# A change to a kernel

A Trainium2 kernel in Tile. Each change is traced through the code before it is run; then its result is given, and at the end why.

## The inputs

From the reference program:

~~~python
D_MODEL = 2048
BATCH = 1
SEQ = 256
DEPTH = 1
HEAD_DIM = 128
N_HEADS_DIFF = 6
N_HEADS_MOBA = 4
N_HEADS_DIL = 6
N_SELF_HEADS = N_HEADS_DIFF + N_HEADS_MOBA + N_HEADS_DIL
W_DIFF = N_HEADS_DIFF * HEAD_DIM
W_MOBA = N_HEADS_MOBA * HEAD_DIM
W_DIL = N_HEADS_DIL * HEAD_DIM
MIX_WIDTH = W_DIFF + W_MOBA + W_DIL
DIFF_QK_DIM = HEAD_DIM // 2
Q_BLOCK = 128
MOBA_BLOCK = 256
MOBA_TOPK = 3
MOBA_Q_CHUNK = 64
DIL_PAIRS = ((128, 1), (512, 4), (2048, 16))
DIL_BLOCK = 128
N_BUCKETS = 32
REL_MAX_DIST = 2048
N_MEM = 256
N_MEM_HEADS = 4
MEM_WIDTH = N_MEM_HEADS * HEAD_DIM
D_FF = 5632
CONV_WIDTH = 3
NORM_EPS = 1e-6
NEG_INF = -1e30
kernel_name = 'hybrid_diff_moba_dilated_trunk'
_drawn_inputs = setup_inputs
def setup_inputs(seed: int = 0) -> dict:
    key = jax.random.key(seed)
    ks = jax.random.split(key, 19)
    f32 = jnp.float32
    def w(k, shape, fan_in):
        return jax.random.normal(k, shape, f32) * fan_in ** -0.5
    def gain(k, shape):
        return 1.0 + 0.02 * jax.random.normal(k, shape, f32)
    return {
        'x': jax.random.normal(ks[0], (BATCH, SEQ, D_MODEL), f32),
        'mem': jax.random.normal(ks[1], (BATCH, N_MEM, D_MODEL), f32),
        'w_in': w(ks[2], (DEPTH, D_MODEL, 3 * MIX_WIDTH), D_MODEL),
        'w_out': w(ks[3], (DEPTH, MIX_WIDTH, D_MODEL), MIX_WIDTH),
        'g_mix': gain(ks[4], (DEPTH, D_MODEL)),
        'diff_lambda': 0.1 * jax.random.normal(ks[5], (DEPTH, 4, DIFF_QK_DIM), f32),
        'diff_subln': gain(ks[6], (DEPTH, HEAD_DIM)),
        'rel_bias_table': 0.3 * jax.random.normal(ks[7], (N_BUCKETS, N_SELF_HEADS), f32),
        'g_cross': gain(ks[8], (DEPTH, D_MODEL)),
        'g_mem': gain(ks[9], (DEPTH, D_MODEL)),
        'w_cq': w(ks[10], (DEPTH, D_MODEL, MEM_WIDTH), D_MODEL),
        'w_ckv': w(ks[11], (DEPTH, D_MODEL, 2 * MEM_WIDTH), D_MODEL),
        'w_co': w(ks[12], (DEPTH, MEM_WIDTH, D_MODEL), MEM_WIDTH),
        'g_ffn': gain(ks[13], (DEPTH, D_MODEL)),
        'w_up': w(ks[14], (DEPTH, D_MODEL, 2 * D_FF), D_MODEL),
        'conv_w': w(ks[15], (DEPTH, CONV_WIDTH, D_FF), CONV_WIDTH),
        'conv_b': 0.01 * jax.random.normal(ks[16], (DEPTH, D_FF), f32),
        'w_down': w(ks[17], (DEPTH, D_FF, D_MODEL), D_FF),
        'g_final': gain(ks[18], (D_MODEL,)),
    }
def setup_inputs(seed=0):
    import zlib
    import numpy as np
    out = dict(_drawn_inputs(seed))
    spreads = {}
    factors = {'g_mix': 3.32,
     'diff_subln': 5.417,
     'g_cross': 8.0,
     'g_mem': 8.0,
     'g_ffn': 4.043,
     'conv_b': 28.277,
     'g_final': 8.083}
    for name, (base, spread) in spreads.items():
        noise = np.random.default_rng([zlib.crc32(name.encode()), seed]).standard_normal(out[name].shape)
        drawn = base * np.exp(spread * noise) if base else spread * noise
        out[name] = __import__('jax').numpy.asarray(drawn.astype(out[name].dtype))
    for name, factor in factors.items():
        out[name] = (out[name] * factor).astype(out[name].dtype)
    return out
~~~

## The kernel

This version passes the check below.

~~~python
import math
from contextlib import ExitStack
import numpy as np
import concourse.bass as bass
import concourse.tile as tile
from concourse import mybir
from concourse.masks import make_identity
from concourse._compat import with_exitstack
F32 = mybir.dt.float32
F32R = mybir.dt.float32r
AF = mybir.ActivationFunctionType
ALU = mybir.AluOpType
AX = mybir.AxisListType
P = 128
D = 2048
S = 256
NT = 2
KD = D // P
HA, HB, HC = 6, 4, 6
NH = HA + HB + HC
DFF = 5632
KF = DFF // P
CW = 3
NMH = 4
MW = NMH * P
NBUCK = 32
EPS = 1e-6
NEG = -1.0e30
LAM_INIT = 0.8 - 0.6 * math.exp(-0.3 * 0)
HALF = 1024
NRAW = 4
NSPLIT = 5
LEAD = 4
NACC = 5
MIX, MEM, CROSS, FFN = range(4)
GCOLS = 128
BUCKET_AT = list(range(17)) + [22, 30, 40, 54, 73, 99, 134, 182, 246]
RL = 384
def bias_constants():
    dist = 255 - np.arange(RL)
    bucket = np.searchsorted(np.array(BUCKET_AT), np.maximum(dist, 0), side="right") - 1
    onehot = np.zeros((NBUCK, RL), np.float32)
    onehot[bucket, np.arange(RL)] = dist >= 0
    add = np.full((NH, RL), NEG, np.float32)
    add[: HA + HB, dist >= 0] = 0.0
    times = (dist <= 128).astype(int) + (dist % 4 == 0) + (dist % 16 == 0)
    seen = (dist >= 0) & (times > 0)
    add[HA + HB :, seen] = np.log(times[seen].astype(np.float64)).astype(np.float32)
    return onehot, add
@with_exitstack
def trunk(ctx, tc, x, mem, w_in, w_out, diff_lambda, rel_bias_table, w_cq, w_ckv, w_co, w_up, conv, w_down,
          g_final, onehot, biasadd, out):
    nc = tc.nc
    PE, DVE, ACT, POOL, SP = nc.tensor, nc.vector, nc.scalar, nc.gpsimd, nc.sync
    PSUM = bass.MemoryType.PSUM
    cst = ctx.enter_context(tc.tile_pool(name="cst", bufs=1))
    wpool = ctx.enter_context(tc.tile_pool(name="wpool", bufs=1))
    tmp = ctx.enter_context(tc.tile_pool(name="tmp", bufs=1))
    buf0 = ctx.enter_context(tc.tile_pool(name="buf0", bufs=1))
    psum = ctx.enter_context(tc.tile_pool(name="psum", bufs=1, space=PSUM))
    dram = ctx.enter_context(tc.tile_pool(name="dram", bufs=1, space=bass.MemoryType.DRAM))
    att_ctx = ExitStack()
    buf1 = att_ctx.enter_context(tc.tile_pool(name="buf1", bufs=1))
    head_ctx = ExitStack()
    pools = {"att": head_ctx.enter_context(tc.tile_pool(name="heads", bufs=1))}
    ctx.enter_context(tc.manual_schedule())
    def acc_tile():
        return psum.tile([P, 512], F32, tag="acc", name="acc", bufs=NACC)
    def at_tile():
        return psum.tile([P, 512], F32, tag="at", name="at", bufs=8 - NACC)
    turn = [0]
    def any_tile():
        turn[0] += 1
        return (acc_tile if turn[0] % 8 < NACC else at_tile)()
    def small(n, name, bufs=4):
        return tmp.tile([P, n], F32, tag=f"sm_{name}", name=name, bufs=bufs)
    class Piece:
        def __init__(self, srcs, mm, extra=None):
            self.srcs, self.mm, self.extra = srcs, mm, extra
            self.raw = None
            self.parts = [None, None]
    pieces = []
    def wsrc(w, row0, nk, col0, ncol):
        pitch = w.shape[-1]
        return bass.AP(tensor=w.tensor, offset=w.offset + row0 * pitch + col0,
                       ap=[[pitch, P], [P * pitch, nk], [1, ncol]])
    def new_raw(p):
        if p.raw is None:
            p.raw = wpool.tile([P, 2 * HALF], F32, tag="raw", name="raw", bufs=NRAW)
    def load(p):
        new_raw(p)
        at = 0
        for src in p.srcs:
            n = 1
            for _, c in src.ap[1:]:
                n *= c
            dst = p.raw[:, at:at + n]
            if len(src.ap) == 3:
                dst = dst.rearrange("p (k n) -> p k n", k=src.ap[1][1])
            SP.dma_start(dst, src)
            at += n
        assert at == 2 * HALF
    def load_half(p, h):
        new_raw(p)
        src = p.srcs[0]
        k = src.ap[1][1] // 2
        half = bass.AP(tensor=src.tensor, offset=src.offset + h * k * src.ap[1][0],
                       ap=[list(src.ap[0]), [src.ap[1][0], k], list(src.ap[2])])
        SP.dma_start(p.raw[:, h * HALF:(h + 1) * HALF].rearrange("p (k n) -> p k n", k=k), half)
    def split_hi(p, h):
        hi = wpool.tile([P, HALF], F32R, tag="hi", name="hi", bufs=NSPLIT)
        lo = wpool.tile([P, HALF], F32R, tag="lo", name="lo", bufs=NSPLIT)
        ACT.copy(hi, p.raw[:, h * HALF:(h + 1) * HALF])
        p.parts[h] = (hi, lo)
        if p.extra is not None and h == 0:
            p.extra[0]()
    def split_lo(p, h):
        hi, lo = p.parts[h]
        DVE.tensor_tensor(lo, p.raw[:, h * HALF:(h + 1) * HALF], hi.bitcast(F32), op=ALU.subtract)
        if p.extra is not None and h == 0:
            p.extra[1]()
    pre, post = {}, {}
    def before(i, f):
        pre.setdefault(i, []).append(f)
    def after(i, f):
        post.setdefault(i, []).append(f)
    def now():
        return 2 * len(pieces)
    cur = [0]
    xin = cst.tile([P, GCOLS + KD * S], F32, name="xin")
    gT = xin[:, :4 * KD + 1]
    subg = gT[:, 4 * KD:]
    xT = xin[:, GCOLS:].rearrange("p (k n) -> p k n", k=KD)
    mhalf = cst.tile([P, 1], F32, name="mhalf")
    POOL.memset(mhalf, -0.5)
    ones = cst.tile([P, 1], F32, name="ones")
    POOL.memset(ones, 1.0)
    ident = cst.tile([P, P], F32, name="ident")
    make_identity(nc, ident)
    def rstd_of(ss, n, width, r=None):
        ms = small(width, f"ms{width}")
        DVE.tensor_scalar(ms, ss, 1.0 / n, EPS, op0=ALU.mult, op1=ALU.add)
        if r is None:
            r = small(width, f"rstd{width}")
        POOL.tensor_tensor(r, ms, mhalf.to_broadcast([P, width]) if width > 1 else mhalf, op=ALU.pow)
        return r
    def high(src, g, dst, k):
        ACT.activation(dst()[:, k, :S], src, AF.Copy, scale=gT[:, g * KD + k:g * KD + k + 1])
    def low(src, g, dst, k):
        DVE.scalar_tensor_tensor(dst()[:, k, S:], src, gT[:, g * KD + k:g * KD + k + 1], dst()[:, k, :S].bitcast(F32),
                                 op0=ALU.mult, op1=ALU.subtract)
    def put(i, src, g, dst, k):
        for j in range(2):
            after(i, lambda j=j: high(src(k + j), g, dst, k + j))
            before(i + 1, lambda j=j: low(src(k + j), g, dst, k + j))
    def xblock(k):
        return xT[:, k, :]
    rcol, rrow = {}, {}
    squares = {}
    def square_part(i, key, c, src):
        st = {}
        def square():
            tag, bufs = ("v", 2) if key == "x" else ("sq", 1) if c else ("sqsum", 2)
            st["t"] = t = pools["att"].tile([P, NT, 512], F32, tag=tag, name="sq", bufs=bufs).rearrange("p t n -> p (t n)")
            if not c:
                squares[key] = t
            ACT.activation(t, src(), AF.Square)
        after(i, square)
        if c:
            before(i + 1, lambda: DVE.tensor_tensor(squares[key], squares[key], st["t"], op=ALU.add))
    def norm_factors(i, key):
        st = {}
        def fold():
            q = squares[key]
            for n in (2 * S, S):
                DVE.tensor_tensor(q[:, :n], q[:, :n], q[:, n:2 * n], op=ALU.add)
        def total():
            st["s"] = at_tile()
            for t in range(NT):
                PE.matmul(st["s"][:, t:t + 1], squares[key][:, t * P:(t + 1) * P], ones, start=True, stop=True)
        def column():
            rcol[key] = tmp.tile([P, 2], F32, name=f"rcol_{key}")
            rstd_of(st["s"][:, :2], D, 2, rcol[key])
        def turn():
            st["p"] = at_tile()
            for t in range(NT):
                PE.matmul(st["p"][:, t * P:(t + 1) * P], rcol[key][:, t:t + 1].to_broadcast([P, P]), ident,
                          start=True, stop=True)
        def row():
            rrow[key] = tmp.tile([P, S], F32, tag="rrow", name="rrow", bufs=2)
            ACT.copy(rrow[key], st["p"][:, :S])
        before(i, fold)
        after(i, total)
        before(i + 1, column)
        after(i + 2, turn)
        after(i + 3, row)
    def square_sum(src, acc, n=512):
        junk = tmp.tile([P, 512], mybir.dt.bfloat16, tag="junk", name="junk", bufs=1)
        ACT.activation(junk[:, :n], src, AF.Square, accum_out=acc)
    def sources(w, ks, col0, ncol):
        srcs, at = [], 0
        while at < len(ks):
            n = 1
            while at + n < len(ks) and ks[at + n] == ks[at] + n:
                n += 1
            srcs.append(wsrc(w, ks[at] * P, n, col0, ncol))
            at += n
        return srcs
    def wstat_chunk(w, col0, src, evac, korder=tuple(range(KD)), bank=acc_tile, wide=True):
        accs = [None] * 4
        last = len(korder) // 4 - 1
        def mm(pi):
            def f(p, h):
                hi, lo = (a.rearrange("p (k n) -> p k n", k=2) for a in p.parts[h])
                if pi == 0 and h == 0:
                    accs[:] = [bank() for _ in range(4)]
                def high(n, j):
                    i = 4 * pi + 2 * h + j
                    w, x = hi[:, j, n * P:(n + 1) * P], src()[:, korder[i], :]
                    if wide:
                        PE.matmul(accs[n], w, x, start=(i == 0), stop=False)
                    else:
                        PE.matmul(accs[n][:, :S], w, x[:, :S], start=(i == 0), stop=False)
                        PE.matmul(accs[n][:, :S], w, x[:, S:], start=False, stop=False)
                def low(n, j):
                    i = 4 * pi + 2 * h + j
                    PE.matmul(accs[n][:, :S], lo[:, j, n * P:(n + 1) * P], src()[:, korder[i], :S], start=False,
                              stop=(i == len(korder) - 1))
                if cur[0] <= 2:
                    for f in (high, low):
                        for j in range(2):
                            for n in range(4):
                                f(n, j)
                    return
                for n in range(4):
                    for j in range(2):
                        high(n, j)
                        low(n, j)
                    if pi == last and h == 1:
                        evac(n, accs[n])
            return f
        for pi in range(last + 1):
            pieces.append(Piece(sources(w, korder[4 * pi:4 * pi + 4], col0, 512), mm(pi)))
    def astat_chunk(w, col0, ncol, src, evac, korder):
        accs = [None] * NT
        nk = 2 * HALF // ncol
        nkh = nk // 2
        last = len(korder) // nk - 1
        def mm(pi):
            def f(p, h):
                hi, lo = (a.rearrange("p (k n) -> p k n", k=nkh) for a in p.parts[h])
                for t in range(NT):
                    if pi == 0 and h == 0:
                        accs[t] = acc_tile()
                    o = accs[t][:, :ncol]
                    for j in range(nkh):
                        i = nk * pi + nkh * h + j
                        k = korder[i]
                        xh = src()[:, k, t * P:(t + 1) * P]
                        xl = src()[:, k, S + t * P:S + (t + 1) * P]
                        PE.matmul(o, xh, hi[:, j, :], start=(i == 0), stop=False)
                        PE.matmul(o, xh, lo[:, j, :], start=False, stop=False)
                        PE.matmul(o, xl, hi[:, j, :], start=False, stop=(i == len(korder) - 1))
                    if pi == last and h == 1:
                        evac(t, o)
            return f
        for pi in range(last + 1):
            pieces.append(Piece(sources(w, korder[pi * nk:(pi + 1) * nk], col0, ncol), mm(pi)))
    def merge(a):
        t = tmp.tile([P, S], F32, tag="mg", name="mg", bufs=4)
        ACT.copy(t, a[:, S:])
        DVE.tensor_tensor(t, a[:, :S], t, op=ALU.add)
        return t
    def turned(a):
        return a.rearrange("p (t n) -> p t n", t=2)[:, :, ::-1]
    def merge_to(n, place, a, scale, key, wait=0, order=lambda a: a):
        m = merge(a)
        before(cur[0] + 1 + wait + n // 2,
               lambda: DVE.scalar_tensor_tensor(place(), order(m), scale, order(rrow[key]), op0=ALU.mult,
                                                op1=ALU.mult))
    def high_low(hi, lo, x, scale=1.0):
        ACT.activation(hi, x, AF.Copy, scale=scale)
        DVE.scalar_tensor_tensor(lo, x, scale, hi.bitcast(F32), op0=ALU.mult, op1=ALU.subtract)
    qT, kT, vN = {}, {}, {}
    hT = {}
    mixed = {}
    cross = {}
    lam = small(1, "lam", 1)
    bias_dram = dram.tile([NH, RL], F32, name="bias_dram")
    BT = {}
    def load_bias(h):
        BT[h] = pools["att"].tile([P, S], F32, tag="bias", name="bias", bufs=4)
        src = bass.AP(tensor=bias_dram.tensor, offset=bias_dram.offset + h * RL, ap=[[1, P], [1, S]])
        SP.dma_start(BT[h], src)
    def store_high(h, dst, o, scale=1.0):
        ACT.activation(dst[:, h, :S], o, AF.Copy, scale=scale)
    def store_low(h, dst, o, scale=1.0):
        DVE.scalar_tensor_tensor(dst[:, h, S:], o, scale, dst[:, h, :S].bitcast(F32), op0=ALU.mult,
                                 op1=ALU.subtract)
    SEG = (slice(0, P), slice(P, 3 * P))
    def products(out, a, b, first=True, last=True):
        for i, (u, w) in enumerate(((0, 0), (0, 1), (1, 0))):
            PE.matmul(out, a[u], b[w], start=first and i == 0, stop=last and i == 2)
    def spare(n):
        return mixed["t"][:, HA + 2 * (n % 2):HA + 2 * (n % 2) + 2, :]
    def parts_high(n, h):
        for j, x in enumerate((qT[h], kT[h])):
            o = P * (1 - j)
            ACT.copy(spare(n)[:, j, o:S], x[:, o:])
    def parts_low(n, h):
        for j, x in enumerate((qT[h], kT[h])):
            o = P * (1 - j)
            DVE.tensor_tensor(spare(n)[:, j, S + o:], x[:, o:], spare(n)[:, j, o:S].bitcast(F32),
                              op=ALU.subtract)
    def scores(n, h, lo=0, hi=P):
        sp = at_tile()
        PE.matmul(sp[:, SEG[0]], qT[h][lo:hi, :P], kT[h][lo:hi, :P], start=True, stop=True)
        w = spare(n)[lo:hi]
        products(sp[:, SEG[1]], [w[:, 0, u * S + P:(u + 1) * S] for u in range(2)],
                 [w[:, 1, u * S:(u + 1) * S] for u in range(2)])
        return sp
    def biased(sp, b, nm):
        s = pools["att"].tile([P, RL], F32, tag="s", name="s", bufs=3)
        m = small(2, "m")
        for t, bt in enumerate((b[:, P:], b)):
            DVE.tensor_tensor_reduce(out=s[:, SEG[t]], in0=sp[:, SEG[t]], in1=bt, scale=1.0, scalar=-3.0e38,
                                     op0=ALU.add, op1=ALU.max, accum_out=m[:, t:t + 1])
        DVE.tensor_scalar_mul(nm, m, -1.0)
        return s
    def exps(s, nm, l):
        for t in range(2):
            ACT.activation(s[:, SEG[t]], s[:, SEG[t]], AF.Exp, bias=nm[:, t:t + 1], accum_out=l[:, t:t + 1])
    def transposed(s):
        pt = at_tile()
        for j in range(3):
            PE.transpose(pt[:, j * P:(j + 1) * P], s[:, j * P:(j + 1) * P], ident)
        return pt
    def copied(pt):
        t = pools["att"].tile([P, RL], F32, tag="pt", name="pt", bufs=4)
        ACT.copy(t.rearrange("p (j n) -> p j n", j=3), pt[:, :3 * P].rearrange("p (j n) -> p j n", j=3)[:, :, ::-1])
        return t
    def set_in(st, key, f):
        st[key] = f()
    def plain_head(i, n, h, v, vcol, ipv=0):
        st = {}
        def softmax():
            st["nm"], st["l"] = small(2, "nm"), small(2, "l2")
            st["s"] = biased(st["sp"], BT[h], st["nm"])
        def normal():
            r = small(2, "r2")
            DVE.reciprocal(r, st["l"])
            for t in range(2):
                DVE.tensor_scalar_mul(st["s"][:, SEG[t]], st["s"][:, SEG[t]], r[:, t:t + 1])
        def pv():
            pt, vv = st["pt"], vN[v]
            st["o"] = o = at_tile()
            c = slice(vcol * P, (vcol + 1) * P)
            PE.matmul(o[:, :S], vv[:, 0, c], pt[:, :S], start=True, stop=False)
            PE.matmul(o[:, P:S], vv[:, 1, c], pt[:, S:3 * P], start=False, stop=True)
        after(i - 1, lambda: parts_high(n, h))
        before(i, lambda: parts_low(n, h))
        after(i, lambda: set_in(st, "sp", lambda: scores(n, h)))
        before(i + 1, softmax)
        after(i + 1, lambda: exps(st["s"], st["nm"], st["l"]))
        before(i + 2, normal)
        after(i + 3, lambda: set_in(st, "tp", lambda: transposed(st["s"])))
        after(i + 4, lambda: set_in(st, "pt", lambda: copied(st["tp"])))
        j = max(i + 5, ipv)
        after(j, pv)
        after(j + 1, lambda: store_high(h, mixed["t"], st["o"][:, :S]))
        before(j + 2, lambda: store_low(h, mixed["t"], st["o"][:, :S]))
    def diff_head(i, n, h, v, vcol):
        st = {}
        def score():
            st["sp"] = [scores(n, h, 64 * c, 64 * c + 64) for c in range(2)]
        def softmax():
            st["nm"], st["l"] = small(4, "nm4"), small(4, "l4")
            st["s"] = [biased(st["sp"][c], BT[h], st["nm"][:, 2 * c:2 * c + 2]) for c in range(2)]
        def exp():
            for c in range(2):
                exps(st["s"][c], st["nm"][:, 2 * c:2 * c + 2], st["l"][:, 2 * c:2 * c + 2])
        def normal():
            r, rl = small(4, "r4"), small(2, "rl")
            DVE.reciprocal(r, st["l"])
            DVE.tensor_scalar_mul(rl, r[:, 2:], lam)
            s0, s1 = st["s"]
            for t in range(2):
                DVE.tensor_scalar_mul(s1[:, SEG[t]], s1[:, SEG[t]], rl[:, t:t + 1])
            for t in range(2):
                DVE.scalar_tensor_tensor(s0[:, SEG[t]], s0[:, SEG[t]], r[:, t:t + 1], s1[:, SEG[t]],
                                         op0=ALU.mult, op1=ALU.subtract)
        def pv():
            pt, vv = st["pt"], vN[v]
            st["o"] = o = at_tile()
            c = slice(vcol * P, (vcol + 1) * P)
            PE.matmul(o[:, :P], pt[:, :P], vv[:, 0, c], start=True, stop=True)
            PE.matmul(o[:, P:S], pt[:, P:S], vv[:, 0, c], start=True, stop=False)
            PE.matmul(o[:, P:S], pt[:, S:3 * P], vv[:, 1, c], start=False, stop=True)
        def square():
            st["ss"] = small(2, "ss2")
            for t in range(2):
                square_sum(st["o"][:, t * P:(t + 1) * P], st["ss"][:, t:t + 1], P)
        def factor():
            st["r"] = rstd_of(st["ss"], P, 2)
        def subnorm():
            st["on"] = pools["att"].tile([P, S], F32, tag="on", name="on", bufs=2)
            for t in range(2):
                DVE.tensor_scalar_mul(st["on"][:, t * P:(t + 1) * P], st["o"][:, t * P:(t + 1) * P],
                                      st["r"][:, t:t + 1])
        def turn():
            st["ot"] = at_tile()
            for t in range(2):
                PE.transpose(st["ot"][:, t * P:(t + 1) * P], st["on"][:, t * P:(t + 1) * P], ident)
        after(i - 1, lambda: parts_high(n, h))
        before(i, lambda: parts_low(n, h))
        after(i, score)
        before(i + 1, softmax)
        after(i + 1, exp)
        before(i + 2, normal)
        after(i + 3, lambda: set_in(st, "tp", lambda: transposed(st["s"][0])))
        after(i + 4, lambda: set_in(st, "pt", lambda: copied(st["tp"])))
        after(i + 5, pv)
        after(i + 6, square)
        before(i + 7, factor)
        before(i + 8, subnorm)
        after(i + 9, turn)
        after(i + 10, lambda: store_high(h, mixed["t"], st["ot"][:, :S], subg))
        before(i + 11, lambda: store_low(h, mixed["t"], st["ot"][:, :S], subg))
    def cross_head(i, h, ipv):
        st = {}
        def score():
            st["sp"] = sp = (acc_tile if h % 2 else at_tile)()
            q, k = qT["x", h], kT["x", h]
            for t in range(2):
                products(sp[:, t * S:(t + 1) * S], [q[:, u, t * P:(t + 1) * P] for u in range(2)],
                         [k[:, u, :] for u in range(2)])
        def maxima():
            m, st["nm"] = small(2, "m"), small(2, "nm")
            DVE.tensor_reduce(m, st["sp"].rearrange("p (t n) -> p t n", t=2), axis=AX.X, op=ALU.max)
            DVE.tensor_scalar_mul(st["nm"], m, -1.0)
        def exp():
            st["s"] = pools["att"].tile([P, 512], F32, tag="s", name="s", bufs=3)
            st["l"] = small(2, "l2")
            for t in range(2):
                sl = slice(t * S, (t + 1) * S)
                ACT.activation(st["s"][:, sl], st["sp"][:, sl], AF.Exp, bias=st["nm"][:, t:t + 1],
                               accum_out=st["l"][:, t:t + 1])
        def normal():
            r = small(2, "r2")
            DVE.reciprocal(r, st["l"])
            for t in range(2):
                sl = slice(t * S, (t + 1) * S)
                DVE.tensor_scalar_mul(st["s"][:, sl], st["s"][:, sl], r[:, t:t + 1])
        def turn():
            st["tp"] = (acc_tile if h % 2 else at_tile)()
            for t in range(2):
                for kb in range(2):
                    PE.transpose(st["tp"][:, (2 * kb + t) * P:(2 * kb + t + 1) * P],
                                 st["s"][:, (2 * t + kb) * P:(2 * t + kb + 1) * P], ident)
        pt = [lambda u=u: cross["t"][:, NMH + 2 * h + u, :] for u in range(2)]
        def low():
            DVE.tensor_tensor(pt[1](), st["tp"], pt[0]().bitcast(F32), op=ALU.subtract)
        def pv():
            vv = [cross["t"][:, 3 * NMH + 2 * u:3 * NMH + 2 * u + 2, h * P:(h + 1) * P] for u in range(2)]
            st["o"] = o = at_tile()
            for kb in range(2):
                products(o[:, :S], [x[:, kb, :] for x in vv], [x()[:, kb * S:(kb + 1) * S] for x in pt],
                         kb == 0, kb == 1)
            high_low(cross["t"][:, h, :S], cross["t"][:, h, S:], o[:, :S])
        after(i, score)
        before(i + 1, maxima)
        after(i + 1, exp)
        before(i + 2, normal)
        after(i + 2, turn)
        after(i + 3, lambda: ACT.copy(pt[0](), st["tp"]))
        before(i + 4, low)
        after(ipv, pv)
    def group(col0, nheads, h0, tag, qscale):
        def put(dst, h, scale):
            def f(n, a):
                dst[h] = t = pools["att"].tile([P, S], F32, tag="qk", name="qk", bufs=16)
                late = 6 if cur[0] < KD // 2 else 0
                if dst is qT:
                    merge_to(n, lambda: t.rearrange("p (t n) -> p t n", t=2), a, scale, "x", late, turned)
                else:
                    merge_to(n, lambda: t, a, scale, "x", late)
            return f
        puts = [put(qT, h0 + i, qscale) for i in range(nheads)] + [put(kT, h0 + i, 1.0) for i in range(nheads)]
        for c in range(2 * nheads // 4):
            wstat_chunk(w_in, col0 + c * 512, lambda: hT["h"], lambda n, a, c=c: puts[4 * c + n](n, a))
        vcol = col0 + 2 * nheads * P
        done = 0
        while done < nheads * P:
            ncol = min(512, nheads * P - done)
            key = (tag, done // 512)
            def evac(t, o, key=key, ncol=ncol):
                if t == 0:
                    vN[key] = pools["att"].tile([P, NT, 512], F32, tag="v", name="v", bufs=2)
                ACT.activation(vN[key][:, t, :ncol], o, AF.Copy, scale=rcol["x"][:, t:t + 1])
            astat_chunk(w_in, vcol + done, ncol, lambda: hT["h"], evac, list(range(KD)))
            done += ncol
    A0, B0, C0 = 0, 3 * HA * P, 3 * (HA + HB) * P
    group(A0, HA, 0, "A", 64 ** -0.5)
    startA = now()
    group(C0, HC, HA + HB, "C", P ** -0.5)
    startC = now()
    group(B0, HB, HA, "B", P ** -0.5)
    startB = now() - 8
    order = []
    for h in range(HA):
        i = startA + (0, 6, 11, 17, 22, 28)[h]
        order.append((i, h))
        diff_head(i, h, h, ("A", h // 4), h % 4)
    for j in range(HC):
        order.append((startC + 3 * j, HA + HB + j))
        plain_head(startC + 3 * j, HA + j, HA + HB + j, ("C", j // 4), j % 4)
    for j in range(HB):
        i = startB + (1, 3, 4, 6)[j]
        order.append((i, HA + j))
        plain_head(i, HA + HC + j, HA + j, ("B", 0), j, startB + 8)
    for i, h in order:
        after(i - 6, lambda h=h: load_bias(h))
    def add_out(c, wide=True):
        def evac(n, a):
            xk = xT[:, 4 * c + n, :]
            if wide:
                DVE.tensor_tensor(xk, a[:, S:], xk, op=ALU.add)
            DVE.tensor_tensor(xk, a[:, :S], xk, op=ALU.add)
        return evac
    def xpart(c):
        return xT[:, 4 * c:4 * c + 4, :].rearrange("p k n -> p (k n)")
    korder = list(range(HA)) + list(range(HA + HB, NH)) + list(range(HA, HA + HB))
    wstat_chunk(w_out, 0, lambda: mixed["t"], add_out(0), korder)
    memdone = now()
    for c in range(1, 4):
        wstat_chunk(w_out, c * 512, lambda: mixed["t"], add_out(c), korder)
    memx = {}
    def load_mem(i):
        memx[i] = pools["att"].tile([P, 4, S], F32, tag="mem", name="memx", bufs=1)
        SP.dma_start(memx[i], mem[:, 4 * i:4 * i + 4, :])
    def new_mem():
        hT["mem"] = buf0.tile([P, KD, 2 * S], F32R, tag="hT", name="hT")
    def open_cross():
        head_ctx.close()
        pools.update(att=att_ctx.enter_context(tc.tile_pool(name="cross", bufs=1)))
    after(memdone - 1, open_cross)
    after(memdone - 1, lambda: load_mem(0))
    before(memdone, new_mem)
    for i in range(4):
        at = memdone + 2 + 6 * i
        for c in range(2):
            put(at + c, lambda k, i=i: memx[i][:, k - 4 * i, :], MEM, lambda: hT["mem"], 4 * i + 2 * c)
        square_part(at + 1, "mem", i, lambda i=i: memx[i].rearrange("p k n -> p (k n)"))
        if i:
            after(at - 3, lambda i=i: load_mem(i))
    startX = now()
    norm_factors(memdone + 23, "mem")
    for c in range(4):
        square_part(memdone + 8 * c, "x1", c, lambda c=c: xpart(c))
    norm_factors(startX + 2, "x1")
    wstat_chunk(w_ckv, 0, lambda: hT["mem"], lambda n, a: put_qk(kT, n, a, 1.0, "mem"))
    def put_qk(dst, n, a, scale, key):
        m = merge(a)
        i = cur[0] + 1 + n // 2
        dst["x", n] = w = pools["att"].tile([P, 2, S], F32R, tag="qk", name="qk", bufs=2 * NMH)
        before(i, lambda: DVE.scalar_tensor_tensor(m, m, scale, rrow[key], op0=ALU.mult, op1=ALU.mult))
        after(i, lambda: ACT.copy(w[:, 0, :], m))
        before(i + 1, lambda: DVE.tensor_tensor(w[:, 1, :], m, w[:, 0, :].bitcast(F32), op=ALU.subtract))
    def new_h1():
        hT["h1"] = buf1.tile([P, KD, 2 * S], F32R, tag="hT", name="hT")
    before(startX, new_h1)
    for i in range(8):
        put(startX + i, xblock, CROSS, lambda: hT["h1"], 2 * i)
    wstat_chunk(w_cq, 0, lambda: hT["h1"], lambda n, a: put_qk(qT, n, a, P ** -0.5, "x1"))
    startV = now()
    def new_cross():
        cross["t"] = buf1.tile([P, KD, 2 * S], F32R, tag="hT", name="hT")
    def evac_v(u):
        def f(t, o):
            hi, lo = (cross["t"][:, 3 * NMH + 2 * w + t, u * S:(u + 1) * S] for w in range(2))
            high_low(hi, lo, o, rcol["mem"][:, t:t + 1])
        return f
    before(startV + 1, new_cross)
    for u in range(2):
        astat_chunk(w_ckv, MW + u * S, S, lambda: hT["mem"], evac_v(u), list(range(KD)))
    for h in range(NMH):
        cross_head(startV + (1, 1, 2, 2)[h], h, startV + (5, 6, 7, 7)[h])
    startO = now()
    for c in range(4):
        wstat_chunk(w_co, c * 512, lambda: cross["t"], add_out(c, False), list(range(NMH)), wide=False)
    startF = now()
    ffn = {}
    def new_h2():
        hT["h2"] = buf0.tile([P, KD, 2 * S], F32R, tag="hT", name="hT")
    before(startO + 1, new_h2)
    for c in range(8):
        put(startO + 2 + c, xblock, FFN, lambda: hT["h2"], 2 * c)
    for c in range(4):
        square_part(startO + 2 * c + 3, "x2", c, lambda c=c: xpart(c))
    def open_ffn():
        att_ctx.close()
        f = ctx.enter_context(tc.tile_pool(name="ffn", bufs=1))
        ffn["p"] = f
        ffn["a"] = f.tile([P, KF, S], F32, name="a")
    after(startF + 6, open_ffn)
    norm_factors(startF + 3, "x2")
    gate = {}
    def evac_g(c, n, a):
        m = merge(a)
        k = 4 * c + n
        def conv():
            DVE.tensor_tensor(m, m, rrow["x2"], op=ALU.mult)
            gate[k] = y = ffn["p"].tile([P, S], F32, tag="y", name="y", bufs=6)
            DVE.tensor_scalar(y, m, convT[:, k, CW - 1:CW], convT[:, k, CW:CW + 1], op0=ALU.mult, op1=ALU.add)
            for j in range(1, CW):
                DVE.scalar_tensor_tensor(y[:, j:], m[:, :S - j], convT[:, k, CW - 1 - j:CW - j], y[:, j:],
                                         op0=ALU.mult, op1=ALU.add)
        before(cur[0] + 1 + n, conv)
        after(cur[0] + 1 + n, lambda: ACT.activation(gate[k], gate[k], AF.Silu))
    def evac_u(c, n, a):
        m = merge(a)
        k = 4 * c + n
        def gated():
            DVE.tensor_tensor(m, m, rrow["x2"], op=ALU.mult)
            DVE.tensor_tensor(ffn["a"][:, k, :], m, gate.pop(k), op=ALU.mult)
        before(cur[0] + 1 + n, gated)
    for c in range(DFF // 512):
        wstat_chunk(w_up, c * 512, lambda: hT["h2"], lambda n, a, c=c: evac_g(c, n, a),
                    bank=any_tile)
        wstat_chunk(w_up, DFF + c * 512, lambda: hT["h2"], lambda n, a, c=c: evac_u(c, n, a),
                    bank=any_tile)
    def turn_back(i, c):
        st = []
        def turn():
            for t in range(NT):
                st.append(any_tile())
                for j in range(4):
                    PE.transpose(st[t][:, j * P:(j + 1) * P], xT[:, 4 * c + j, t * P:(t + 1) * P], ident)
        def back():
            for t in range(NT):
                ACT.copy(xtok(t, c), st[t])
        after(i, turn)
        after(i + 1, back)
    def xtok(t, c):
        return xT[:, 4 * c + 2 * t:4 * c + 2 * t + 2, :].rearrange("p k n -> p (k n)")
    for c in range(4):
        turn_back(startF + 20 + 8 * c, c)
    outs = {}
    parts = {}
    TAIL = 2
    def a_high(k):
        f = ffn["p"]
        hi = f.tile([P, S], F32R, tag="ah", name="ah", bufs=4)
        lo = f.tile([P, S], F32R, tag="al", name="al", bufs=4)
        ACT.copy(hi, ffn["a"][:, k, :])
        parts[k] = hi, lo
    def a_low(k):
        hi, lo = parts[k]
        DVE.tensor_tensor(lo, ffn["a"][:, k, :], hi.bitcast(F32), op=ALU.subtract)
    def down_mm(p, k, h, t, n):
        hi, lo = p.parts[h]
        ah, al = (a[:, t * P:(t + 1) * P] for a in parts[k])
        o = outs[t, 2 * h + n]
        wh, wl = hi[:, n * 512:(n + 1) * 512], lo[:, n * 512:(n + 1) * 512]
        PE.matmul(o, ah, wh, start=(k == 0), stop=False)
        PE.matmul(o, ah, wl, start=False, stop=False)
        PE.matmul(o, al, wh, start=False, stop=(k == KF - 1))
    ss3 = small(8, "ss3", 1)
    fin = {}
    def finish(n, t, og, r):
        col = slice(n * 512, (n + 1) * 512)
        if t and n % 2:
            DVE.scalar_tensor_tensor(og[:, col], xtok(t, n), r, gfin["t"][:, col], op0=ALU.mult, op1=ALU.mult)
        elif t or n < 2:
            ACT.activation(og[:, col], og[:, col], AF.Copy, scale=r)
        else:
            (DVE, POOL)[n - 2].tensor_scalar_mul(og[:, col], og[:, col], r)
        SP.dma_start(out[t * P:(t + 1) * P, col], og[:, col])
    def down(k):
        def f(p, h):
            if k == 0 and h == 0:
                for t in range(NT):
                    for n in range(4):
                        outs[t, n] = any_tile()
            fin[k] = p
            if k < KF - TAIL:
                for t in range(NT):
                    for n in range(2):
                        down_mm(p, k, h, t, n)
            elif k == KF - 1 and h == 1:
                done = None
                for t in range(NT):
                    og = wpool.tile([P, 2 * HALF], F32, tag="raw", name="raw", bufs=NRAW)
                    ms = small(2, "msf")
                    ss = ss3[:, 4 * t:4 * t + 4]
                    for n in range(4):
                        for kk in range(KF - TAIL, KF):
                            down_mm(fin[kk], kk, n // 2, t, n % 2)
                        col = slice(n * 512, (n + 1) * 512)
                        xc = xtok(t, n)
                        DVE.tensor_tensor(xc, outs[t, n], xc, op=ALU.add)
                        square_sum(xc, ss[:, n:n + 1])
                        if done:
                            for m in ((3, 0, 1), (2,), (), ())[n]:
                                finish(m, *done)
                        gains = ((), (0,), (), (2,)) if t else ((0,), (1,), (2,), (3,))
                        for m in gains[n]:
                            col = slice(m * 512, (m + 1) * 512)
                            DVE.tensor_tensor(og[:, col], xtok(t, m), gfin["t"][:, col], op=ALU.mult)
                    DVE.reduce_sum(ms[:, 0:1], ss[:, :3], axis=AX.X)
                    DVE.tensor_scalar(ms[:, 0:1], ms[:, 0:1], 1.0 / D, EPS, op0=ALU.mult, op1=ALU.add)
                    DVE.scalar_tensor_tensor(ms[:, 1:2], ss[:, 3:4], 1.0 / D, ms[:, 0:1], op0=ALU.mult, op1=ALU.add)
                    r = small(1, "rfin")
                    POOL.tensor_tensor(r, ms[:, 1:2], mhalf, op=ALU.pow)
                    done = t, og, r
                for n in range(4):
                    finish(n, *done)
        return f
    for k in range(KF):
        src = bass.AP(tensor=w_down.tensor, offset=w_down.offset + k * P * D, ap=[[D, P], [1, D]])
        pieces.append(Piece([src], down(k), (lambda k=k: a_high(k), lambda k=k: a_low(k))))
    gfin = {}
    def load_final():
        gfin["t"] = ffn["p"].tile([P, D], F32, name="gfin")
        SP.dma_start(gfin["t"], bass.AP(tensor=g_final.tensor, offset=g_final.offset, ap=[[0, P], [1, D]]))
    after(startF + 10, load_final)
    def load_x(a, n):
        c = slice(GCOLS + a * S if a else 0, GCOLS + (a + n) * S)
        SP.dma_start(xin[:, c], x[:, c])
    def load_block(eng, p, k):
        new_raw(p)
        src = p.srcs[0]
        eng.dma_start(p.raw[:, k * 512:(k + 1) * 512],
                      bass.AP(tensor=src.tensor, offset=src.offset + k * src.ap[1][0],
                              ap=[list(src.ap[0]), list(src.ap[2])]))
    load_x(0, 2)
    load_block(ACT, pieces[0], 0)
    load_block(SP, pieces[0], 1)
    ACT.copy(small(1, "first", 1), mhalf)
    load_x(2, 2)
    load_half(pieces[0], 1)
    load_x(4, 2)
    load_half(pieces[1], 0)
    load_x(6, 2)
    load_half(pieces[1], 1)
    load_x(8, 4)
    load_half(pieces[2], 0)
    load_half(pieces[2], 1)
    load_x(12, 4)
    hold = wpool.tile([P, 2 * HALF], F32, tag="raw", name="raw", bufs=NRAW)
    POOL.memset(hold[:, :1], 0.0)
    before(8, lambda: DVE.tensor_copy(small(1, "held", 1), hold[:, :1]))
    warm = acc_tile()
    for _ in range(24):
        PE.transpose(warm[:, :P], ident, ident)
    hT["h"] = buf0.tile([P, KD, 2 * S], F32R, tag="hT", name="hT")
    def put_x(k):
        for f in (high, low):
            for j in range(2):
                f(xblock(k + j), MIX, lambda: hT["h"], k + j)
    def split(i):
        split_hi(pieces[i // 2], i % 2)
        split_lo(pieces[i // 2], i % 2)
    put_x(0)
    p = pieces[0]
    p.parts[0] = hi, lo = [wpool.tile([P, HALF], F32R, tag=t, name=t, bufs=NSPLIT) for t in ("hi", "lo")]
    for j in range(2):
        c = slice(j * 512, (j + 1) * 512)
        ACT.copy(hi[:, c], p.raw[:, c])
        DVE.tensor_tensor(lo[:, c], p.raw[:, c], hi[:, c].bitcast(F32), op=ALU.subtract)
    put_x(2)
    split(1)
    load(pieces[3])
    nload = 4
    for i in range(6):
        after(i, lambda i=i: (put_x(2 * i + 4), split(i + 2)))
    for c in range(4):
        square_part(c + 5, "x", c, lambda c=c: xpart(c))
    norm_factors(10, "x")
    mixed["t"] = buf1.tile([P, KD, 2 * S], F32R, tag="hT", name="hT")
    table = cst.tile([NBUCK, NH], F32, name="table")
    convT = cst.tile([P, KF, CW + 1], F32, name="convT")
    oh = pools["att"].tile([P, RL], F32, tag="s", name="s", bufs=3)[:NBUCK]
    badd = pools["att"].tile([P, RL], F32, tag="s", name="s", bufs=3)[:NH]
    lp = pools["att"].tile([P, S], F32, tag="on", name="on", bufs=2).rearrange("p (a b) -> p a b", a=4)
    def load_small():
        SP.dma_start(table, rel_bias_table)
        SP.dma_start(oh, onehot)
        SP.dma_start(badd, biasadd)
        SP.dma_start(lp, bass.AP(tensor=diff_lambda.tensor, offset=diff_lambda.offset, ap=[[0, P], [64, 4], [1, 64]]))
        SP.dma_start(convT, conv)
    after(6, load_small)
    def setup_small():
        DVE.tensor_scalar_mul(subg, subg, 1.0 - LAM_INIT)
        e = small(2, "lamsum", 1)
        for i in range(2):
            j = tmp.tile([P, 64], F32, tag="lj", name="lj", bufs=1)
            DVE.tensor_tensor_reduce(out=j, in0=lp[:, 2 * i, :], in1=lp[:, 2 * i + 1, :], scale=1.0, scalar=0.0,
                                     op0=ALU.mult, op1=ALU.add, accum_out=e[:, i:i + 1])
        ACT.activation(e, e, AF.Exp)
        DVE.tensor_tensor(lam, e[:, 0:1], e[:, 1:2], op=ALU.subtract)
        DVE.tensor_scalar_add(lam, lam, LAM_INIT)
        pr = at_tile()
        PE.matmul(pr[:NH, :RL], table, oh, start=True, stop=True)
        rev = pools["att"].tile([P, RL], F32, tag="s", name="s", bufs=3)[:NH]
        DVE.tensor_tensor(rev, pr[:NH, :RL], badd, op=ALU.add)
        POOL.dma_start(bias_dram, rev)
    after(15, setup_small)
    nsplit = 8
    for i in range(2 * len(pieces)):
        cur[0] = i
        new = []
        while nsplit < min(2 * len(pieces), i + 1 + LEAD if i > 2 else 0):
            while nload < len(pieces) and nload <= nsplit // 2 + NRAW - 2:
                load(pieces[nload])
                nload += 1
            new.append((pieces[nsplit // 2], nsplit % 2))
            nsplit += 1
        for p, h in new:
            split_hi(p, h)
        for f in pre.pop(i, []):
            f()
        for p, h in new:
            split_lo(p, h)
        pieces[i // 2].mm(pieces[i // 2], i % 2)
        for f in post.pop(i, []):
            f()
    assert not pre and not post, (sorted(pre), sorted(post))
def packed(a):
    return a.reshape(-1, P, a.shape[-1]).transpose(1, 0, 2)
def kernel(**inputs):
    import concourse.bacc as bacc
    from concourse.bass_utils import run_bass_kernel_spmd
    v = {name: np.asarray(a) for name, a in inputs.items()}
    gains = [packed(v[n][0][:, None])[:, :, 0] for n in ("g_mix", "g_mem", "g_cross", "g_ffn")]
    x = np.zeros((P, GCOLS + KD * S), np.float32)
    x[:, :4 * KD + 1] = np.concatenate(gains + [v["diff_subln"][0][:, None]], axis=1)
    x[:, GCOLS:] = packed(v["x"][0].T).reshape(P, -1)
    conv = packed(np.concatenate([v["conv_w"][0], v["conv_b"]], axis=0).T)
    onehot, add = bias_constants()
    arrays = {"x": x, "mem": packed(v["mem"][0].T), "w_in": v["w_in"][0],
              "w_out": v["w_out"][0], "diff_lambda": v["diff_lambda"][0], "rel_bias_table": v["rel_bias_table"],
              "w_cq": v["w_cq"][0], "w_ckv": v["w_ckv"][0], "w_co": v["w_co"][0], "w_up": v["w_up"][0],
              "conv": conv, "w_down": v["w_down"][0], "g_final": v["g_final"], "onehot": onehot, "biasadd": add}
    arrays = {f"in_{name}": np.ascontiguousarray(a) for name, a in arrays.items()}
    nc = bacc.Bacc("TRN2", target_bir_lowering=False, num_devices=1)
    args = [nc.dram_tensor(name, a.shape, mybir.dt.from_np(a.dtype), kind="ExternalInput").ap()
            for name, a in arrays.items()]
    args.append(nc.dram_tensor("out_0", (S, D), F32, kind="ExternalOutput").ap())
    with tile.TileContext(nc) as tc:
        trunk(tc, *args)
    r = run_bass_kernel_spmd(nc, [arrays], core_ids=[0])
    return np.asarray(r.results[0]["out_0"]).reshape(1, S, D)
~~~

## The check

Each version is built for the chip and then run in the instruction-level simulator with its race detector on. The run must end, and the outputs must be finite and agree with the reference within bounds. A version can fail by a data race, a semaphore race, a deadlock, NaN or inf, wrong values, a read of memory that it has not written, or a refusal by the build. The simulator fills memory that was never written with NaN and refuses most reads of bytes that still belong to an earlier tile. Tile gives a tile its slot at its first write; tiles of one tag take their slots in the order in which the code first writes them, while other ready work may be reordered; a deadlock over slots is found when the kernel is built.

## Change 1, to the kernel above

~~~diff
--- before.py
+++ after.py
@@ -312,13 +312,23 @@
             o = P * (1 - j)
             DVE.tensor_tensor(spare(n)[:, j, S + o:], x[:, o:], spare(n)[:, j, o:S].bitcast(F32),
                               op=ALU.subtract)
-    def scores(n, h, lo=0, hi=P):
-        sp = at_tile()
-        PE.matmul(sp[:, SEG[0]], qT[h][lo:hi, :P], kT[h][lo:hi, :P], start=True, stop=True)
-        w = spare(n)[lo:hi]
-        products(sp[:, SEG[1]], [w[:, 0, u * S + P:(u + 1) * S] for u in range(2)],
-                 [w[:, 1, u * S:(u + 1) * S] for u in range(2)])
-        return sp
+    def scores(n, h, rows):
+        sps = [at_tile() for _ in rows]
+        for sp, r in zip(sps, rows):
+            PE.matmul(sp[:, SEG[0]], qT[h][r, :P], kT[h][r, :P], start=True, stop=True)
+        def rest():
+            for i, (u, v) in enumerate(((0, 0), (0, 1), (1, 0))):
+                for sp, r in zip(sps, rows):
+                    w = spare(n)[r]
+                    PE.matmul(sp[:, SEG[1]], w[:, 0, u * S + P:(u + 1) * S], w[:, 1, v * S:(v + 1) * S],
+                              start=(i == 0), stop=(i == 2))
+        last.append(rest)
+        return sps
+    last = []
+    def rest_of_scores():
+        for f in last:
+            f()
+        last.clear()
     def biased(sp, b, nm):
         s = pools["att"].tile([P, RL], F32, tag="s", name="s", bufs=3)
         m = small(2, "m")
@@ -341,7 +351,7 @@
         return t
     def set_in(st, key, f):
         st[key] = f()
-    def plain_head(i, n, h, v, vcol, ipv=0):
+    def plain_head(i, itr, ipv, n, h, v, vcol):
         st = {}
         def softmax():
             st["nm"], st["l"] = small(2, "nm"), small(2, "l2")
@@ -359,20 +369,20 @@
             PE.matmul(o[:, P:S], vv[:, 1, c], pt[:, S:3 * P], start=False, stop=True)
         after(i - 1, lambda: parts_high(n, h))
         before(i, lambda: parts_low(n, h))
-        after(i, lambda: set_in(st, "sp", lambda: scores(n, h)))
+        after(i, lambda: set_in(st, "sp", lambda: scores(n, h, [slice(0, P)])[0]))
         before(i + 1, softmax)
         after(i + 1, lambda: exps(st["s"], st["nm"], st["l"]))
         before(i + 2, normal)
-        after(i + 3, lambda: set_in(st, "tp", lambda: transposed(st["s"])))
-        after(i + 4, lambda: set_in(st, "pt", lambda: copied(st["tp"])))
-        j = max(i + 5, ipv)
+        after(itr, lambda: set_in(st, "tp", lambda: transposed(st["s"])))
+        after(itr + 1, lambda: set_in(st, "pt", lambda: copied(st["tp"])))
+        j = ipv
         after(j, pv)
         after(j + 1, lambda: store_high(h, mixed["t"], st["o"][:, :S]))
         before(j + 2, lambda: store_low(h, mixed["t"], st["o"][:, :S]))
     def diff_head(i, n, h, v, vcol):
         st = {}
         def score():
-            st["sp"] = [scores(n, h, 64 * c, 64 * c + 64) for c in range(2)]
+            st["sp"] = scores(n, h, [slice(0, 64), slice(64, P)])
         def softmax():
             st["nm"], st["l"] = small(4, "nm4"), small(4, "l4")
             st["s"] = [biased(st["sp"][c], BT[h], st["nm"][:, 2 * c:2 * c + 2]) for c in range(2)]
@@ -419,10 +429,10 @@
         before(i + 2, normal)
         after(i + 3, lambda: set_in(st, "tp", lambda: transposed(st["s"][0])))
         after(i + 4, lambda: set_in(st, "pt", lambda: copied(st["tp"])))
-        after(i + 5, pv)
-        after(i + 6, square)
-        before(i + 7, factor)
-        before(i + 8, subnorm)
+        after(i + 6, pv)
+        after(i + 7, square)
+        before(i + 8, factor)
+        before(i + 9, subnorm)
         after(i + 9, turn)
         after(i + 10, lambda: store_high(h, mixed["t"], st["ot"][:, :S], subg))
         before(i + 11, lambda: store_low(h, mixed["t"], st["ot"][:, :S], subg))
@@ -508,16 +518,19 @@
     startB = now() - 8
     order = []
     for h in range(HA):
-        i = startA + (0, 6, 11, 17, 22, 28)[h]
+        i = startA + 6 * h
         order.append((i, h))
         diff_head(i, h, h, ("A", h // 4), h % 4)
     for j in range(HC):
-        order.append((startC + 3 * j, HA + HB + j))
-        plain_head(startC + 3 * j, HA + j, HA + HB + j, ("C", j // 4), j % 4)
-    for j in range(HB):
-        i = startB + (1, 3, 4, 6)[j]
+        i = startC + 3 * j
+        order.append((i, HA + HB + j))
+        plain_head(i, i + 3, i + 6, HA + j, HA + HB + j, ("C", j // 4), j % 4)
+    for j, at in enumerate(((2, 5, 8), (2, 5, 9), (6, 8, 12), (6, 9, 12))):
+        i, itr, ipv = (startB + a for a in at)
         order.append((i, HA + j))
-        plain_head(i, HA + HC + j, HA + j, ("B", 0), j, startB + 8)
+        plain_head(i, itr, ipv, HA + HC + j, HA + j, ("B", 0), j)
+    for i in range(startA, startB + 9):
+        after(i, rest_of_scores)
     for i, h in order:
         after(i - 6, lambda h=h: load_bias(h))
     def add_out(c, wide=True):
~~~

### Trace

1. The hunks, in order.
   - `scores` now takes `rows`. It writes SEG[0] of each `at` bank and queues the split products on `last`, which `rest_of_scores` drains.
   - `plain_head` takes `itr` (transpose step) and `ipv` (PV step).
   - `diff_head` passes two row slices. `pv`, `square`, `factor` and `subnorm` each move one step later, so `pv` is at i+6.
   - Head starts: A at `startA + 6 * h`; C at 3j with PV at i+6; B at new triples.
   - `rest_of_scores` is registered for steps startA to startB+8.
   - Touched: tags `at` (3 banks), `s`, `pt`, `v` (2), `bias` (4), `qk` (16), and the `spare` columns of `mixed["t"]`.

2. Step numbers. Group A has 3 `wstat_chunk`s of 4 pieces (24 steps), a V chunk of 512 columns (4 pieces, 8 steps) and one of 256 columns (nk=8, 2 pieces, 4 steps). So startA = 36. Group C has the same size, so startC = 72. Group B has 16+8 steps and ends at 96, so startB = 88. `w_out` chunk 0 is steps 96 to 103, and `head_ctx` closes after step 103.

3. Is `rest` run before its bank is read? `score` is in post[i]. `rest_of_scores` is registered after all heads, so it comes later in the same post list. `softmax` is in pre[i+1]. The range 36..96 covers every start (36..66, 72..87, 90, 94). `last` in the chunk functions is their own local. Closed.

4. Do the interleaved groups harm accumulation? Each `sp` is its own bank. SEG[0] is one finished matmul before the SEG[1] start. The Trainium skill's PSUM page says that a first matmul clears bits over the bank and not data, so SEG[0] survives. The two row slices of a diff head write different banks, so different row tiles do not share one. Operand rows 0-63 and 64-127 match between q and k. Closed.

5. Do the `spare` columns collide with stored heads? B has n = 12..15: columns 6-7, 8-9, 6-7, 8-9. The starts are 90, 90, 94, 94, so the last read is in post[94]. The first store into column 6 is `store_high` in post[97]. Heads 8 and 9 are stored by pre[102] and read at step 103; heads 6 and 7 by pre[99] and read at 102. C's last head (n=11, step 87) ends before n=13 writes in post[89]. Closed.

6. Are the operands ready? B's k is evacuated and merged at mm(87) and scaled into its `qk` tiles in pre[88] and pre[89]; `parts_high` is in post[89]. B's V is written at mm(95) and first PV is in post[96]. Transposes at 93, 93, 96, 97 follow `normal` at pre[92] and pre[96]. Closed.

7. Do three `at` banks suffice? Post[36+6h], h ≥ 1: the previous head's `pv` output plus two `sp` make three. Post[75]: `turn`, a transpose and a score make three. Post[90]: C4 `pv`, C5 transpose, B0 and B1 scores make four. B1's first matmul waits for C5's bank, released by ACT `copied` in post[91], which stands ahead of B0's `exps` in that list and needs nothing from the stalled PE. Its preceding `split_hi` needs a slot freed by mm(90), already issued. A stall, not a cycle. The printed kernel already makes such a fourth demand in post[97].

8. Small tags. `qk`: the C k tiles in pre[60..61] need 8 freed; heads 0 to 3 (last start 54) give 8. B's k tiles in pre[88..89] need 16; twelve from A and four from C0 and C1 exist. `bias`: at 84 the live ones are C4, C5, B0, B1, four. `s` peaks at two. Closed.

9. Tag `v`, bufs=2. Who holds it? `vN[key] = pools["att"].tile(... tag="v", name="v", bufs=2)` is first written by the ACT evacuation with t == 0. The `vN` tiles in order are A0 (mm 31), A1 (mm 35), C0 (mm 67), C1 (mm 71) and B0 (mm 95). A0 serves heads 0-3: head 3 starts at 54, PV in post[60], so C0 at 67 gets its slot. A1 serves heads 4 and 5: head 5 starts at 36+30 = 66, and `after(i + 6, pv)` puts its last read in post[72]. Before the change it was at 64+5 = 69, ahead of mm(71). So at mm(71) A1 and C0 hold both slots (C0's first read is post[78]), and the ACT evacuation of C1 must wait for the PE instruction in post[72].

10. Can PE reach post[72]? Between stands mm(72), the first half of B's q chunk: `accs[:] = [bank() for _ in range(4)]`, four `acc` banks out of `NACC = 5`. The two banks of C1's `astat_chunk` (t=0, t=1) are released only by their ACT evacuations. Both write the `v` tile, and t=0 is the blocked first write. Free banks: 5-2 = 3. The loop goes n = 0, 1, 2, and n = 3 finds no bank.

11. The cycle:
   - PE at mm(72), n=3, waits for an `acc` bank;
   - that bank waits for ACT's C1 evacuation;
   - that waits for A1's slot;
   - that waits for head 5's `pv`, which is behind mm(72) on PE.

   Could another release break it? C0's slot is freed still later, and no other `acc` tile is live. Splits for step 72 were made at step 68, so mm(72) really does get as far as n=3.

12. Could `pv` be moved ahead? Its `pt` is copied in post[70] and an `at` bank is free, so its data is ready. Only a reordering on PE would save it. The kernel enters `tc.manual_schedule()`, which points to the written order being kept on each engine; how far it allows hoisting is not shown. The former placing (head 5's PV at 69) kept clear of this point. Other later tags: C's V tiles are last read in post[93], before B's V at mm(95) needs a slot; one is free after post[87]. Closed.

13. Weighing. Values, `spare` and the `at` banks hold up. The cycle at steps 71 and 72 over `v` and `acc` is certain if PE keeps written order, and would be found as a slot deadlock at build. The forecast is a deadlock, with the remaining doubt resting on whether the scheduler hoists `pv`.

Verdict before the run: it deadlocks (chance of passing: 24 in 100).

### Result

The version deadlocked.

~~~text
DeadlockException: Deadlock detected!
Tile v_2289 (needed by I-2290, InstActivation from kernel.py::509) is waiting for a slot of tag 'v' (without tag= or offset=, a tile's tag is its name) of pool 'heads' (bufs=2); all of that tag's slots are held by v_1068, v_2137.
Tile acc_2317 (needed by I-2330, InstMatmult from kernel.py::221) is waiting for a slot of tag 'acc' (without tag= or offset=, a tile's tag is its name) of pool 'psum' (bufs=5); all of that tag's slots are held by acc_2173, acc_2186, acc_2314, acc_2315, acc_2316.
Tile raw_2450 (needed by I-2451, InstDMACopy from kernel.py::100) is waiting for a slot of tag 'raw' (without tag= or offset=, a tile's tag is its name) of pool 'wpool' (bufs=4); all of that tag's slots are held by raw_2155, raw_2239, raw_2306, raw_2379.
If the tiles on a line above must be live at the same time, raise bufs= for their tag or give some of them another tag.
  line 863, in kernel: with tile.TileContext(nc) as tc:
~~~

## Trying a fix

Steps 9 to 11 found it. In the message v_1068 is A1 and v_2137 is C0; v_2289 is C1. acc_2173 and acc_2186 are C1's uncopied accumulators, acc_2314 to acc_2316 are mm(72)'s first three banks, and acc_2317 is its fourth.

~~~diff
--- before.py
+++ after.py
@@ -519,5 +519,5 @@
     order = []
     for h in range(HA):
-        i = startA + 6 * h
+        i = startA + min(6 * h, 28)
         order.append((i, h))
         diff_head(i, h, h, ("A", h // 4), h % 4)
~~~

Only head 5 moves, from 66 to 64, so its `pv` falls in post[70], before C1's evacuation in mm(71), and A1's slot can be freed. The new risk is post[64]: head 3's `turn` output, head 4's transpose and two scores want four `at` banks. ACT's earlier-written `copied` releases one without needing the stalled PE. The crowded steps 90, 94 and 97 recount as waits without a cycle. Chance of passing: 88 in 100.

The patched version passed the check.

The pass confirms that a start at 64, with its PV in post[70], removes the deadlock; the patched version was not run on a chip. It cures the fault and gives up only the even six-step spacing at head 5, now four steps after head 4. Starting at 66 with that head's `pv` at i+5, in post[71], also precedes mm(72) in the code; no run tested it.

## Why change 1 failed

The deciding rule is that when all of a tag's slots are held, its next tile waits until the last use of one of the tiles holding them is done, while head 5's `pv` stayed behind mm(72) on PE, where the code writes it. The first half comes from `bufs=2` and the message, the second from the written order and the result. Before the change, head 5's PV in post[69] was written ahead of both C1's evacuation and mm(72).

On a chip. The build stops while the instructions are being ordered, so no program exists and nothing reaches a chip.

The trace in hindsight. Steps 9 to 11 decided it, and the message bears them out. Step 12 left open whether the scheduler would hoist `pv` past mm(72), since how far `tc.manual_schedule()` allows reordering is not printed; the result shows that this did not rescue the build. Step 7 called the fourth `at` demand in post[90] a stall and not a cycle. The patched version keeps the C and B starts and so makes the same demand, and it passed, which bears that step out.

To carry over. When a schedule change moves the last reader of a slot-limited tile later, compare its step with the first write of the tile that takes its slot. Then check whether an earlier instruction on the reader's engine waits, directly or through other engines, for that blocked write or for work behind it; here it was a bank that the blocked write must release.
